# A change to a kernel

A Trainium2 kernel in raw Bass. Each change is traced through the code before it is run; then its result is given, and at the end why.

## The inputs

From the reference program:

~~~python
D_MODEL = 1024
BATCH = 1
SEQ = 512
DEPTH = 1
D_BRANCH = 512
N_BRANCHES = 3
EPS = 1e-6
GMLP_CHUNK = 128
GMLP_GROUPS = 4
GMLP_GDIM = D_BRANCH // GMLP_GROUPS
GLA_HEADS = 4
GLA_DK = D_BRANCH // 2 // GLA_HEADS
GLA_DV = D_BRANCH // GLA_HEADS
GLA_GATE_RANK = 16
GLA_GATE_TAU = 16.0
GLA_CHUNK = 64
DSA_HEADS = 4
DSA_HDIM = D_BRANCH // DSA_HEADS
DSA_IDX_HEADS = 4
DSA_IDX_DIM = 64
DSA_QBLOCK = 128
DSA_TOPK_MAX = 256
N_BUCKETS = 32
MAX_DISTANCE = 128
N_GROUPS = 4
EXPERTS_PER_GROUP = 4
N_EXPERTS = N_GROUPS * EXPERTS_PER_GROUP
D_EXPERT = 256
TOPK_IN_GROUP = 2
IN_SIZES = (
    D_BRANCH, D_BRANCH,
    GLA_HEADS * GLA_DK, GLA_HEADS * GLA_DK,
    GLA_HEADS * GLA_DV, GLA_HEADS * GLA_DV,
    GLA_GATE_RANK,
    DSA_HEADS * DSA_HDIM, DSA_HEADS * DSA_HDIM, DSA_HEADS * DSA_HDIM,
    DSA_IDX_HEADS * DSA_IDX_DIM, DSA_IDX_DIM, DSA_IDX_HEADS,
    N_BRANCHES * D_MODEL,
)
N_IN = sum(IN_SIZES)
MIX_WIDTH = D_MODEL
HEAD_DIM = 64
NSA_HEADS = 8
CONV_K = 3
def setup_inputs(seed=0):
    out = dict(first_inputs(seed))
    for name, value in second_inputs(seed + 1).items():
        if name != "x":
            out[name + "_2"] = value
    return out
def setup_inputs(seed=0):
    import zlib
    import numpy as np
    out = dict(_drawn_inputs(seed))
    spreads = {}
    factors = {'gmlp_ln_g': 5.03,
     'gmlp_ln_b': 32.152,
     'gmlp_b_s': 3.288,
     'gla_b_gate': 6.562,
     'gla_norm_g': 3.509,
     'dsa_qnorm_g': 8.0,
     'dsa_knorm_g': 8.0,
     'rel_bias': 2.714,
     'b_branch_gate': 4.902,
     'b_group': 49.258,
     'b_router': 55.357}
    for name, (base, spread) in spreads.items():
        noise = np.random.default_rng([zlib.crc32(name.encode()), seed]).standard_normal(out[name].shape)
        drawn = base * np.exp(spread * noise) if base else spread * noise
        out[name] = __import__('jax').numpy.asarray(drawn.astype(out[name].dtype))
    for name, factor in factors.items():
        out[name] = (out[name] * factor).astype(out[name].dtype)
    return out
~~~

## The kernel

This version passes the check below. Parts that the changes do not touch are left out, as marked.

~~~python
from contextlib import ExitStack
import numpy as np
import concourse.bass as bass
from concourse import mybir
from concourse.alu_op_type import AluOpType as ALU
ACT = mybir.ActivationFunctionType
F32 = mybir.dt.float32
F32R = mybir.dt.float32r
U32 = mybir.dt.uint32
I32 = mybir.dt.int32
AX = mybir.AxisListType
P = 128
# ... lines 13 to 23 left out
BANKS = 6
# ... lines 25 to 34 left out
CONST = {"ident": 128, "ones": 128, "causal": 128, "noadm": 128, "band": 128, "levels": 8 * 128, "cmpmask": ST * 32,
# ... lines 36 to 44 left out
CON, NCONST = offsets(CONST)
# ... lines 46 to 56 left out
NPIECES = sum(n for _, n in STREAM)
KIND = []
for _name, _n in STREAM:
    for _ in range(_n):
        KIND.append("mod" if _name.startswith("mod") else "split")
MOE_AT = sum(n for name, n in STREAM[:[name for name, _ in STREAM].index("moe0")])
# ... lines 63 to 82 left out
for _n, _piece in enumerate((t, j) for t in PAIR_TASKS for j in range(MOE_PIECES)):
    ORDER.append(_piece)
    for _ in range(GAPS.get(_n, 0)):
# ... lines 86 to 113 left out
def build(nc, stream, xT, memT, cols_d, rows_d, const_d, wsT, gate2_d, relT, onehot, router_d,
          cw1_d, cw2_d, peT, out):
    ctx = ExitStack()
    with ctx:
        sems = {}
        def sem(name):
            if name not in sems:
                sems[name] = ctx.enter_context(nc.semaphore("s_" + name))
            return sems[name]
        def sb(name, shape, dt=F32):
            return ctx.enter_context(nc.sbuf_tensor("b_" + name, shape, dt))
# ... lines 125 to 133 left out
        con = sb("con", [P, NCONST])
# ... lines 135 to 145 left out
        ps = ctx.enter_context(nc.psum_tensor("ps", [P, BANKS + 2, 512], F32))
# ... lines 147 to 159 left out
        ident = con[:, CON["ident"]:CON["ident"] + P]
        ones = con[:, CON["ones"]:CON["ones"] + P]
        causal = con[:, CON["causal"]:CON["causal"] + P]
        noadm = con[:, CON["noadm"]:CON["noadm"] + P]
        band = con[:, CON["band"]:CON["band"] + P]
        levelmask = tiles(con[:, CON["levels"]:CON["levels"] + LEVELS * P], LEVELS)
        cmpmask = tiles(con[:, CON["cmpmask"]:CON["cmpmask"] + ST * 32], ST)
# ... lines 167 to 183 left out
        rstds = [rstd, ar(8192, 512), ps[:, 7, :]]
        summand = ps[:, 6, :]
# ... lines 186 to 207 left out
        qs = tiles(ar(2048, 1024), 2)
# ... lines 209 to 258 left out
        def route(name, n=4):
            at_ = CON["route"] + ROUTE[name]
            return con[:, at_:at_ + n]
# ... lines 262 to 313 left out
        bank_groups = {"main": list(range(BANKS)), "out": [BANKS, BANKS + 1], "side": [], "logits": [], "turned": []}
        turn = {group: 0 for group in bank_groups}
        released_by = {}
# ... lines 317 to 350 left out
            return KD * m + (min(KD, 3 * part) if m < 12 and CONV_UNITS[m] == 3 else 4 * part)
        CONV_END = conv_over(11)
        HALVES = 4
        OUT_FROM = CONV_END + 2
        def out_half_steps_by(i):
            return max(0, 4 * HALVES * (i - OUT_FROM + 1) // (len(units2) + ULAG + 1 - OUT_FROM))
        def out_half_over(m):
            return min(i for i in range(len(units2) + ULAG + 1) if out_half_steps_by(i) >= 4 * m + 4)
        last_job = {"dsa": {job[1]: i for i, job in enumerate(jobs1)}}
        TLAG = 3
        def heads(ap):
            return ap[:, :, 0:P].rearrange("p g (j n) -> p g j n", j=4)[:, :, :, 0:NCMP]
        def acts_by(t, e):
            return sum(TASK_BLOCKS[u] for u, _ in ACTS[:ACTS.index((t, e)) + 1])
        def staged_by(t, h):
            return sum(TASK_BLOCKS[u] for u, _ in STAGES[:STAGES.index((t, h)) + 1])
        RSTDS_BY_N0 = 1 + 4 + 8 + 1
        TURNED_BEHIND = {(0, 1): (1, (0, 1)), (0, 2): (1, (2,)), (0, 3): (1, (3,)),
                         (1, 1): (2, (0,)), (1, 3): (2, (1,)), (1, 5): (2, (2,)), (1, 7): (2, (3,)),
                         (1, 10): (4, (0,)), (1, 11): (4, (1,)), (2, 1): (4, (2,)), (2, 3): (4, (3,)),
                         (2, 5): (3, (0,)), (2, 7): (3, (1,)), (2, 9): (3, (2,)), (2, 11): (3, (3,))}
        Y_BEHIND = {9: (0, 1), 10: (2, 3, 4), 11: (5, 6, 7)}
        SLOT_ORDER = [0, 1, 2, 4, 3]
        block = ctx.enter_context(nc.Block())
        @block.tensor
        def _(pe):
            def open_bank(key, frees, group="main", times=1, by=None):
                b = bank_groups[group][turn[group] % len(bank_groups[group])]
                turn[group] += 1
                if b in released_by:
                    pe.wait_ge(sem(released_by[b][0]), released_by[b][1])
                if by is None:
                    by = handed[frees] = handed.get(frees, 0) + times
                released_by[b] = frees, by
                bank_of[key] = b
                return ps[:, b, :]
            def open_pair(key, frees, group, times=1):
                b = bank_groups[group][turn[group] % len(bank_groups[group])]
                turn[group] += 1
                for one in (b, b + 1):
                    if one in released_by:
                        pe.wait_ge(sem(released_by[one][0]), released_by[one][1])
                handed[frees] = handed.get(frees, 0) + times
                for one in (b, b + 1):
                    released_by[one] = frees, handed[frees]
                bank_of[key] = b
                return ps[:, b:b + 2, :]
            def share_banks(**groups):
# ... lines 399 to 404 stand in the diff
            def weight_tile():
                if here["tile"] == PIECE:
                    here["tile"] = 0
                    here["piece"] += 1
                if here["tile"] % PART == 0:
                    split_part(here["tile"] // PART)
                n, slot = here["tile"], here["piece"] % SPLIT_SLOTS
                here["tile"] += 1
                return slot, n * P
            def piece_over(ins, *keys):
                mark(ins, *keys)
                piece_end.append(marks[0])
            def three(o, ahi_, alo_, bhi_, blo_, start, stop):
                pe.matmul(o, ahi_, bhi_, start=start, stop=False)
                pe.matmul(o, ahi_, blo_, start=False, stop=False)
                return pe.matmul(o, alo_, bhi_, start=False, stop=stop)
            def linear(key, outs, nk, hi, lo, k0, frees, split_key=None, n=S, ready=0, behind=None):
                outs = list(outs)
                if split_key and 2 * nk == PIECE:
                    here["piece"] += 1
                    slot = here["piece"] % SPLIT_SLOTS
                    o = [open_bank((key, m), frees(m) if callable(frees) else frees) for m in outs[:2]]
                    for k in range(nk):
                        if k >= ready:
                            pe.wait_ge(sem("lo"), SPLITS[split_key] + k - ready + 1)
                        for i in range(2):
                            if (i * nk + k) % PART == 0:
                                split_part((i * nk + k) // PART)
                            c = (i * nk + k) * P
                            ins = three(o[i][:, 0:n], whi[:, slot, c:c + P], wlo[:, slot, c:c + P],
                                        hi[:, k0 + k, 0:n], lo[:, k0 + k, 0:n], k == 0, k == nk - 1)
                            if k == nk - 1:
                                (piece_over if i else mark)(ins, (key, outs[i]))
                    if behind:
                        behind(outs[1])
                    outs, split_key = outs[2:], None
                for m in outs:
                    o = open_bank((key, m), frees(m) if callable(frees) else frees)
                    for k in range(nk):
                        if split_key and m == outs[0]:
                            pe.wait_ge(sem("lo"), SPLITS[split_key] + k + 1)
                        slot, c = weight_tile()
                        ins = three(o[:, 0:n], whi[:, slot, c:c + P], wlo[:, slot, c:c + P],
                                    hi[:, k0 + k, 0:n], lo[:, k0 + k, 0:n], k == 0, k == nk - 1)
                        keys = [(key, m)] if k == nk - 1 else []
                        if here["tile"] == PIECE:
                            piece_over(ins, *keys)
                        elif keys:
# ... lines 453 to 483 left out
            def norm_sum(key, n, width=S, group="main"):
                o = open_bank(key, "mean_square_read", group)
                for k in range(n):
                    pe.wait_ge(sem("squares"), len(squares) + 1)
                    ins = pe.matmul(o[:, 0:width], ones, sq[len(squares) % 2][:, 0:width],
# ... lines 489 to 491 left out
            def linear_summed(outs, tile_of, hi, lo, split_key, sum_key, ahead=None, added=False):
# ... lines 493 to 500 left out
                for k in range(KD):
                    if ahead and k + 2 < KD:
                        ahead(k + 2)
                    pe.wait_ge(sem("lo"), SPLITS[split_key] + k + 1)
                    for i, (key, _) in enumerate(outs):
                        n, t = tile_of(k, i)
                        here["piece"] = first + n
                        if t % PART == 0:
                            split_part(t // PART)
                        slot, c = (first + n) % SPLIT_SLOTS, t * P
                        ins = three(o[key], whi[:, slot, c:c + P], wlo[:, slot, c:c + P],
                                    hi[:, k, :], lo[:, k, :], k == 0, k == KD - 1)
                        used[n] = used.get(n, 0) + 1
                        keys = [key] if k == KD - 1 else []
                        if used[n] == PIECE:
                            piece_over(ins, *keys)
                        elif keys:
                            mark(ins, *keys)
                    if added:
                        continue
                    pe.wait_ge(sem("squares"), len(squares) + 1)
                    ins = pe.matmul(total, ones, sq[len(squares) % 2], start=k == 0, stop=k == KD - 1)
                    mark(ins, *([sum_key] if k == KD - 1 else []))
                    squares.append(marks[0])
                if added:
                    norm_product(sum_key, KD)
            def by_tiles(k, i):
                return i // 2, (i % 2) * KD + k
            def by_rows(k, i):
                return k // 4, (k % 4) * 4 + i
            def norm_product(key, n, group="main"):
                square_base[key] = len(squares), adds[0]
                assert len(squares) % 2 == 0 and n % 2 == 0
                adds[0] += n - 2
                o = open_bank(key, "mean_square_read", group)
                pe.wait_ge(sem("squares_added"), adds[0])
                pe.matmul(o[:, :], ones, square_at(key, 0), start=True, stop=False)
                pe.wait_ge(sem("squares"), len(squares) + n)
                mark(pe.matmul(o[:, :], ones, square_at(key, n - 1), start=False, stop=True), key)
                squares.extend([marks[0]] * n)
            def mod_products(lo_, hi_):
                for n in range(lo_, hi_):
                    pe.wait_ge(sem("mod_used"), 2 * n + 2)
                    o = open_bank(("mod", n), "mod_read")
                    for m in range(4):
                        ins = pe.matmul(o[:, m:m + 1], accmod(n)[:, m * P:(m + 1) * P], ones[:, 0:1],
                                        start=True, stop=True)
                    mark(ins, ("mod", n))
            pe.wait_ge(sem("const_in"), 16)
# ... lines 550 to 555 stand in the diff
                o = open_bank(("vec", i), "vec_read")
                mark(pe.matmul(o[0:12, 0:n], Yf[0:33, 2048:2060], Yf[0:33, 2060 + c0:2060 + c0 + n],
                               start=True, stop=True), ("vec", i))
            linear("au", range(4), KD, hhi, hlo, 0, "gelu_u")
            linear("gqk", range(2), KD, hhi, hlo, 0, "gla_qk")
            mod_products(4, 5)
            linear("gqk", range(2, 4), KD, hhi, hlo, 0, "gla_qk")
# ... lines 563 to 568 stand in the diff
            pe.wait_ge(sem("gate2_in"), 16)
            for a in range(2):
                o = open_bank(("z", a), "z_read")
                mark(pe.matmul(o[:, 0:S], g2[:, a * P:(a + 1) * P], misc[0:16, :], start=True, stop=True), ("z", a))
            o = open_bank("iw", "iw_read")
            for T in range(ST):
                ins = pe.transpose(o[:, T * P:(T + 1) * P], misc[:, T * P:(T + 1) * P], ident)
            mark(ins, "iw")
            linear_tokens("gv", 512, hhi, hlo, "gla_v")
            mod_products(8, 10)
            for g in range(4):
                if g == 0:
                    pe.wait_ge(sem("ln_done"), 4)
                    pe.wait_ge(sem("spatial_masked"), 1)
                o = open_bank(("mix", g), "mix_read")
                for c in range(ST):
                    ins = pe.matmul(o[:, c * P:(c + 1) * P], gv_[:, c, g * P:(g + 1) * P], wsm[:, g, :],
                                    start=True, stop=True)
                mark(ins, ("mix", g))
            def merge(n, hi, lo, k0, split_key, between=()):
                step = dict(between)
                for half in range(2):
                    m = 4 * half
                    for i in (0, 2):
                        linear(("gate", n), range(m + i, m + i + 2), KD, hhi, hlo, 0, "gate_read")
                        if (half, i) in step:
                            step[half, i]()
                    if half == 0:
                        pe.wait_ge(sem("lo"), SPLITS[split_key] + 4)
                    linear(("up", n), range(m, m + 4), 4, hi, lo, k0, "up_read")
                    if (half, 4) in step:
                        step[half, 4]()
            def attn_of(h, c):
                at_ = ((h % 2) * 8 + 2 * c + h // 2) * P
                return attn[:, at_:at_ + P]
            def level(lv):
                if lv < LEVELS - 1:
                    pe.wait_ge(sem("level_scaled"), 2 * (lv + 1))
                qk_q, qk_k = (qs, ksc) if lv < LEVELS - 1 else (qg, kg)
                for n in range(4):
                    o = open_bank(("level", lv, n), "level_read")
                    r = slice(64 * (n % 2), 64 * (n % 2) + 64)
                    for i in range(4):
                        cs = slice((2 * (n // 2) + i // 2) * P, (2 * (n // 2) + i // 2 + 1) * P)
                        ins = pe.matmul(o[:, i * P:(i + 1) * P], qk_k[r, i % 2, cs], qk_q[r, i % 2, cs],
                                        start=True, stop=True)
                    mark(ins, ("level", lv, n))
            merge(0, ahi, alo, 0, "ya", {(0, 4): lambda: level(0), (1, 0): lambda: level(1), (1, 2): lambda: level(2),
# ... lines 617 to 620 left out
            share_banks(main=[6, 7, 0, 1, 2, 3, 4, 5])
# ... lines 622 to 629 left out
            share_banks(main=[4, 5, 6, 7, 0, 1, 2])
# ... lines 631 to 640 left out
            share_banks(main=[0, 1, 2, 4])
            pe.wait_ge(sem("state"), 3)
            pe.wait_ge(sem("level_read"), 4 * LEVELS)
            for h in range(4):
                r = slice(64 * (h % 2), 64 * (h % 2) + 64)
                o = open_bank(("og", h), "og_read")
                for c in range(ST):
# ... lines 648 to 650 left out
                    if c:
                        ins = pe.matmul(o[:, cs], state[r, c - 1, (h // 2) * P:(h // 2 + 1) * P],
                                        qs[r, h // 2, cs], start=False, stop=True)
# ... lines 654 to 660 left out
            share_banks(side=[0, 1, 2, 4])
            index_products(1)
            share_banks(main=[5])
            linear("dk", [0], KD, hhi, hlo, 0, "dk_read")
            share_banks(main=[6, 7])
            mod_products(10, 12)
            share_banks(main=[3, 6])
# ... lines 668 to 670 left out
            share_banks(main=[7, 6, 3])
# ... lines 672 to 675 left out
            share_banks(main=[0, 1, 2, 4, 6, 3])
# ... lines 677 to 679 left out
            share_banks(main=[5, 0, 1, 2, 3, 4], side=[])
            share_banks(side=[6, 7])
            def qk_norms(h):
                norm_sum(("sum_dq", h), 1, group="side")
                norm_sum(("sum_dk", h), 1, group="side")
            merge(1, ahi, alo, 4, "yb", {(0, 0): lambda: qk_norms(0), (0, 2): lambda: qk_norms(1),
                                         (0, 4): lambda: qk_norms(2), (1, 0): lambda: qk_norms(3)})
            def attention(jobs, name, logits, values, out_key, out_open):
                outs = {}
                for i in range(len(jobs) + TLAG + 1):
                    if i < len(jobs):
                        o = open_bank((name, i), name + "_logits_read")
                        mark(logits(o, jobs[i]), (name, i))
# ... lines 693 to 709 left out
            def pair_attention(units, name, logits, values, beside=None):
                frees, times = ("mem_exp", 2) if name == "mem" else (name + "_logits_read", 1)
                for i in range(len(units) + ULAG + 1):
                    if i < len(units):
                        o = open_pair((name, i), frees, "logits", times)
                        mark(logits(o, units[i]), (name, i))
# ... lines 716 to 718 left out
                    if 0 <= n < len(units):
                        kind, T, _, nt, w = units[n]
                        pe.wait_ge(sem(name + "_probs"), n + 1)
                        o = open_pair((name + "T", n), name + "_probsT", "turned")
# ... lines 723 to 729 left out
                    if n >= 0:
# ... lines 731 to 737 left out
                        ins = values(ps[:, bank_of[key], :], units[n], probsT[name][n % len(probsT[name])])
                        mark(ins, key, (name + "V", n))
            def dsa_logits(o, job):
                _, T, h, nt, w = job
                return pe.matmul(o[:, 0:w], dq[:, h, T * P:(T + 1) * P], dk[:, h, 0:w], start=True, stop=True)
            def dsa_values(o, job, pt):
                _, T, h, nt, w = job
# ... lines 745 to 756 left out
            share_banks(main=[0, 1, 2], side=[3], rows=[4, 5, 6, 7])
            pe.wait_ge(sem("mod_read"), 12)
            o = open_bank("router_shift", "router_read", "side")
            for k in range(KD):
                ins = pe.matmul(o[:, 0:20], mod[:, 24 + k:25 + k].to_broadcast([P, P]), router[:, k, :],
                                start=k == 0, stop=k == KD - 1)
            mark(ins, "router_shift")
            def routed(k):
                if k == 0:
                    open_bank("router", "router_read", "side")
                o = ps[:, bank_of["router"], :]
# ... lines 768 to 773 left out
            def h2_turned(T, half, group):
                o = open_bank(("h2_tok", T, half), "h2_tok", group)
# ... lines 776 to 778 left out
            def routed_behind(m):
                for i in {1: (), 2: (0,), 3: (1, 2)}.get(m, (m - 1,)):
                    routed(i)
            linear("wout", range(KD), KD, hhi, hlo, 0, "wout_read", "merged", behind=routed_behind)
            square_base["sum_h2"] = len(squares), adds[0]
            adds[0] += KD - 2
            o = open_bank("sum_h2", "mean_square_read")
            pe.wait_ge(sem("squares_added"), adds[0])
            for T in range(ST):
                pe.matmul(o[:, T:T + 1], sq[0][:, T * P:(T + 1) * P], ones[:, 0:1], start=T == 0, stop=False)
            h2_turned(0, 0, "rows")
            pe.wait_ge(sem("squares"), len(squares) + KD)
            for T in range(ST):
                ins = pe.matmul(o[:, T:T + 1], square_at("sum_h2", KD - 1)[:, T * P:(T + 1) * P], ones[:, 0:1],
                                start=False, stop=T == ST - 1)
            mark(ins, "sum_h2")
            squares.extend([marks[0]] * KD)
            routed(KD - 1)
            h2_turned(0, 1, "rows")
            h2_turned(1, 0, "rows")
            share_banks(side=[2, 3])
            pe.wait_ge(sem("grouped"), 1)
            o = open_bank("counts", "counts_read", "side")
            mark(pe.matmul(o[:, 0:16], ones_r, goh_r, start=True, stop=True), "counts")
            h2_turned(1, 1, "rows")
            o = open_bank("places", "places_read", "side")
            pe.matmul(o[:, 0:16], causal_r, goh_r, start=True, stop=False)
            for T in range(ST - 1):
                ins = pe.matmul(tiles(o[:, 4 * T + 4:16], ST - 1 - T), ones_r,
                                tiles(goh_r, ST)[:, T, :].unsqueeze(1).to_broadcast([P, ST - 1 - T, 4]),
                                start=False, stop=T == ST - 2)
            mark(ins, "places")
            for T, half in ((2, 0), (2, 1), (3, 0), (3, 1)):
                h2_turned(T, half, "rows")
            def slots_filled(key, blocks, times):
                o = open_bank(key, "slots_known", "side")
                for T in range(ST):
                    pe.wait_ge(sem("in_slot"), times + T + 1)
                    for b in blocks:
                        ins = pe.matmul(o[:, 2 * b:2 * b + 2], in_slot[:, T, b * P:(b + 1) * P], token_r[:, T, :],
                                        start=b == blocks[0] and T == 0, stop=b == blocks[-1] and T == ST - 1)
                mark(ins, key)
            slots_filled("slots0", range(2), 0)
            slots_filled("slots1", range(2, SLOT_BLOCKS), ST)
            share_banks(main=[0, 1, 2, 3], turned=[4, 5, 6, 7])
            def next_piece():
                here["piece"] += 1
                return here["piece"] % SPLIT_SLOTS
# ... lines 827 to 832 stand in the diff
                else:
                    pe.wait_ge(sem("rows_gathered"), 16 * (SLOT_BLOCKS - TASK_SLOT[2]))
                for q in qs:
                    o = open_bank(("slot_h", t, q), "slot_lo", "turned", 2)
                    for k in (2 * q, 2 * q + 1):
                        for b in blocks:
                            c = (k % 2) * 2 * P + b * P
                            ins = pe.transpose(o[:, c:c + P], slot_rows[TASK_SLOT[t] + b][:, k * P:(k + 1) * P], ident)
                    mark(ins, ("slot_h", t, q))
            def act_turned(t, e):
                nb = TASK_BLOCKS[t]
                pe.wait_ge(sem("slot_act"), acts_by(t, e))
                o = open_bank(("act", t, e), "act_lo", "turned")
                for i in range(2):
                    for b in range(nb):
                        ins = pe.transpose(o[:, (i * nb + b) * P:(i * nb + b + 1) * P],
                                           act_of(t, e)[:, b, i * P:(i + 1) * P], ident)
                mark(ins, ("act", t, e))
            def y_turned(d):
                pe.wait_ge(sem("single_gathered"), 16 * (1 + ST))
                o = open_bank(("y", d), "spread_added", "side")
                for T in range(ST):
                    ins = pe.transpose(o[:, T * P:(T + 1) * P], y_tok[:, T, d * P:(d + 1) * P], ident)
                mark(ins, ("y", d))
            def spread_tile(d):
                blocks = range(TASK_BLOCKS[LAST])
                pe.wait_ge(sem("token_of"), TASK_BLOCKS[LAST])
                pe.wait_ge(sem("out_lo"), TASK_BLOCKS[LAST] * (d // 4 + 1))
                o = open_bank(("spread", d), "spread_added", "side")
                for b in blocks:
                    token_of = ahi[:, 0:4, token_cols(b)]
                    pe.matmul(o, hhi[:, d, slot_cols(LAST, b)], token_of, start=b == 0, stop=False)
                    ins = pe.matmul(o, hlo[:, d, slot_cols(LAST, b)], token_of, start=False, stop=b == blocks[-1])
                mark(ins, ("spread", d))
            def gate_up(t, j):
                blocks = range(TASK_BLOCKS[t])
                e, half = divmod(j, 2)
                slot = next_piece()
                if half == 0:
                    for b in blocks:
                        open_bank(("slot_gu", t, e, b), "slot_act", by=acts_by(t, e) - blocks[-1] + b)
                for n in range(PARTS):
                    k = 4 * half + n
                    split_part(n)
                    if e == 0:
                        pe.wait_ge(sem("slot_lo"), KD * SLOT_ORDER.index(t) + k + 1)
                    for b in blocks:
                        ins = three(ps[:, bank_of["slot_gu", t, e, b], :], hhi[:, k, slot_cols(t, b)], hlo[:, k, slot_cols(t, b)],
# ... lines 881 to 885 left out
            def down_rows(t, j):
# ... lines 887 to 895 left out
                for m in range(PARTS):
# ... lines 897 to 899 left out
                    for b in blocks:
                        ins = three(ps[:, bank_of["slot_out", t, h, b], :], ahi[:, f, slot_cols(t, b)], alo[:, f, slot_cols(t, b)],
# ... lines 902 to 912 left out
            share_banks(turned=[4, 5], side=[6, 7])
# ... lines 914 to 925 left out
            share_banks(main=[0, 1, 2, 3, 4], side=[5, 6, 7])
# ... lines 927 to 938 left out
            share_banks(main=[0, 1, 2, 3, 4, 5], side=[])
# ... lines 940 to 942 left out
            for i, src in enumerate((kc_pad, vc_pad)):
                o = tiles(open_bank(("hid", i), "chid")[:, 0:2 * (NCMP + 2)], 2)
                pe.matmul(o, ident, zeros[:, 0:1].unsqueeze(1).to_broadcast([P, 2, NCMP + 2]), start=True, stop=False)
# ... lines 946 to 971 left out
            def out_half_step(m, k):
# ... lines 973 to 977 left out
                ins = three(ps[:, bank_of["out_half", m], :], whi[:, slot, c:c + P], wlo[:, slot, c:c + P],
# ... lines 979 to 984 left out
            share_banks(main=[0, 1, 2, 3, 4, 5], side=[7])
# ... lines 986 to 1037 left out
            share_banks(logits=[0, 2], turned=[4], out=[6])
            pair_attention(units2, "nsa", nsa_logits, nsa_values, conv_beside)
            share_banks(main=[0, 1, 2, 3, 5, 6, 7, 4], side=[4])
            def wout2_half(ms, k0, split_key=None):
                for m in ms:
                    if k0 == 0 or m < HALVES:
                        open_bank(("wout2", m), "wout2_read", by=m + 1)
                    for k in range(k0, k0 + 4):
                        if split_key and m == ms[0]:
                            pe.wait_ge(sem("lo"), SPLITS[split_key] + k - k0 + 1)
                        slot, c = weight_tile()
                        ins = three(ps[:, bank_of["wout2", m], :], whi[:, slot, c:c + P], wlo[:, slot, c:c + P],
                                    ahi[:, k, :], alo[:, k, :], k == (4 if m < HALVES else 0), k == KD - 1)
                    keys = [("wout2", m)] if k == KD - 1 else []
                    if here["tile"] == PIECE:
                        piece_over(ins, *keys)
                    elif keys:
                        mark(ins, *keys)
            def mem_sums():
                o = open_bank("sum_mem", "mean_square_read", "side")
                adds[0] += 2
                pe.wait_ge(sem("squares_added"), adds[0])
                halves_ = mem_sq[:, 0:MEM], mem_sq[:, MEM:2 * MEM]
                for n in range(2):
                    pe.matmul(o[:, 0:MEM], ones, halves_[n], start=n == 0, stop=False)
                for T in range(2):
                    for n in range(2):
                        ins = pe.matmul(o[:, MEM + T:MEM + T + 1], halves_[n][:, T * P:(T + 1) * P], ones[:, 0:1],
                                        start=False, stop=T == 1 and n == 1)
                mark(ins, "sum_mem")
                squares.extend([marks[0]] * 2)
            norm_product("sum_conv", 4, "side")
            wout2_half([4], 0)
            norm_product("sum_nsa", 4, "side")
            wout2_half([5, 6, 7], 0)
            wout2_half([0, 1, 2, 3], 4, "nsa")
            share_banks(side=[5])
            mem_sums()
            wout2_half([4, 5, 6, 7], 4)
            share_banks(main=[0, 1, 2, 3, 4, 5])
            pe.wait_ge(sem("lo"), SPLITS["mem"] + KD)
            linear("memk", [0], KD, hhi, hlo, 0, "memk_read", n=MEM)
            norm_product("sum_w2", KD)
            adds[0] += 1
            linear("memk", [1], KD, hhi, hlo, 0, "memk_read", n=MEM)
            linear_tokens("memv", 256, hhi, hlo, "memv_read", nt=2)
            linear_summed([(("memq", m), "memq_read") for m in range(2)], by_tiles, ahi, alo, "n2", "sum_n2")
            def mem_logits(o, unit):
                _, T, a, nt, w = unit
                for g in range(2):
                    ins = pe.matmul(o[:, g, 0:w], mq[half(g), a, T * P:(T + 1) * P], mk[half(g), a, :],
                                    start=True, stop=True)
                return ins
            def mem_values(o, unit, pt):
                _, T, a, nt, w = unit
                for j in range(nt):
                    for g in range(2):
                        c = 64 * (2 * a + g)
# ... lines 1096 to 1110 stand in the diff
            def x_turned(i):
                half, T = divmod(i, ST)
                o = open_bank(("x_tok", i), "x_tok")
                for k in range(4):
                    ins = pe.transpose(o[:, k * P:(k + 1) * P], X[:, 4 * half + k, T * P:(T + 1) * P], ident)
                mark(ins, ("x_tok", i))
            def down(g, nt):
                first, total, waited = here["piece"] + 1, 2 * nt * 4, set()
                for half in range(2):
                    o = [open_bank((("fd", g), half * ST + T), "fd_read") for T in range(ST)]
                    rows_at = {}
                    for k in range(nt):
                        rows_at.setdefault((half * nt + k) * 4 // PIECE, []).append(k)
                    for piece, ks in rows_at.items():
                        here["piece"] = first + piece
                        slot = here["piece"] % SPLIT_SLOTS
                        for T in range(ST):
                            for k in ks:
                                t = (half * nt + k) * 4 % PIECE
                                if T == 0:
                                    split_part(t // PART)
                                    if half == 0:
                                        pe.wait_ge(sem("lo"), SPLITS[f"ffn{g}"] + k + 1)
                                ts = slice(T * P, (T + 1) * P)
                                ins = three(o[T], ahi[:, k, ts], alo[:, k, ts],
                                            whi[:, slot, t * P:t * P + 512], wlo[:, slot, t * P:t * P + 512],
                                            k == 0, k == nt - 1)
                            keys = [(("fd", g), half * ST + T)] if k == nt - 1 else []
                            if T == ST - 1 and t + 4 == PIECE:
                                piece_over(ins, *keys)
                            elif keys:
                                mark(ins, *keys)
            for m in range(0, FFN_TILES[0], 2):
                if m:
                    linear(("fg", 0), range(m, m + 2), KD, hhi, hlo, 0, "fg_read")
                    linear(("fu", 0), range(m, m + 2), KD, hhi, hlo, 0, "fu_read")
                x_turned(m)
                x_turned(m + 1)
            down(0, FFN_TILES[0])
            for g, nt in ((1, FFN_TILES[1]), (2, FFN_TILES[2])):
                for m in range(0, nt, 2):
                    linear(("fg", g), range(m, m + 2), KD, hhi, hlo, 0, "fg_read")
                    linear(("fu", g), range(m, m + 2), KD, hhi, hlo, 0, "fu_read")
                down(g, nt)
            assert here["piece"] + 1 == KIND.count("split") == len(piece_end), (here, KIND.count("split"), len(piece_end))
        def bank(key, w=512):
            return ps[:, bank_of[key], 0:w]
# ... lines 1158 to 1167 left out
        def _(act):
# ... lines 1169 to 1251 left out
            for i, (c0, n) in enumerate(((0, REV), (REV, 512), (REV + 512, 512))):
                evacuate(("vec", i), vecs[:, c0:c0 + n], "vec_read", src=ps[0:12, bank_of[("vec", i)], 0:n])
# ... lines 1254 to 1294 left out
            run(nc.scalar.activation(edec, edec, ACT.Ln, bias=ones[:, 0:1]), "softplus")
# ... lines 1296 to 1367 left out
            def attention(jobs, name, out_of):
                log_exp_table()
                for i in range(len(jobs) + TLAG + 2):
                    if 0 <= i - TLAG < len(jobs):
# ... lines 1372 to 1376 left out
                        evacuate((name + "T", n), ring[n % len(ring)][:, 0:nt * P], name + "_probsT",
                                 src=ps[:, bank_of[(name + "T", n)], 0:nt * P])
# ... lines 1379 to 1388 left out
            def pair_attention(units, name, out_of, after=None):
                log_exp_table()
                for i in range(len(units) + ULAG + 1):
                    n = i - ULAG
                    if 0 <= n < len(units):
                        kind, T, _, nt, w = units[n]
# ... lines 1395 to 1399 left out
                        evacuate((name + "T", n), ring[n % len(ring)][0:rows_, :, 0:nt * P], name + "_probsT",
                                 src=ps[0:rows_, b:b + 2, 0:nt * P])
                    if i < len(units):
                        kind, T, _, nt, w = units[i]
# ... lines 1404 to 1409 left out
                        else:
                            act.wait_ge(sem(name + "_max"), maxima_by(units, i))
                            for g in range(2):
                                src = ps[:, b + g, 0:w] if kind == "mem" else pb[:, g, 0:w]
# ... lines 1414 to 1461 left out
            def slot_hi(t, qs=range(4)):
                nb = TASK_BLOCKS[t]
                for k in (2 * q + i for q in qs for i in range(2)):
# ... lines 1465 to 1559 left out
            for i in range(2):
                finished(act, ("hid", i))
                hid = tiles(ps[:, bank_of[("hid", i)], 0:2 * (NCMP + 2)], 2)
# ... lines 1563 to 1570 left out
            evacuate("vcmp", vcmp, "vcmp_read", src=ps[0:NCMP, bank_of["vcmp"], 0:128])
# ... lines 1572 to 1602 left out
            for k in range(HALVES):
                act.wait_ge(sem("wout2_read"), k + 1)
                square_for("sum_w2", k, Y[:, k, :])
                if k == 1:
                    finished(act, "sum_mem")
                    sums = ps[:, bank_of["sum_mem"], MEM:MEM + 2]
# ... lines 1609 to 1620 left out
            for k in range(KD):
                hi_of("n2", k, ahi[:, k, :], src=X[:, k, :], ready=("res1", k + 1), gain=col("norms", 16 + k))
                squares_of(1, lambda _: X[:, k, :])
                if k == 2:
                    for T in range(2):
                        evacuate(("memv", T), mv_[:, T, :], "memv_read", w=MEM, scale=mem_rstd[:, T:T + 1])
# ... lines 1627 to 1669 left out
        def _(dve):
# ... lines 1671 to 1714 left out
            for i, (name, n) in enumerate(STREAM):
                first[name] = sum(x for _, x in STREAM[:i])
# ... lines 1717 to 1746 left out
            run(V.tensor_tensor(wsm, wsm, causal.unsqueeze(1).to_broadcast([P, 4, P]), ALU.mult), "spatial_masked")
# ... lines 1748 to 1779 left out
            def mixed(g, dst):
                finished(dve, ("mix", g))
                dve.wait_ge(sem("gelu_u"), 4)
                b_ = rows[:, ROW["b_s"] + g * P:ROW["b_s"] + (g + 1) * P].unsqueeze(1).to_broadcast([P, ST, P])
# ... lines 1784 to 1789 left out
            for n in range(8):
                c_ = slice(n * P, (n + 1) * P)
                run(V.tensor_tensor_scan(bcum[:, c_], ones, edec[:, c_], 0.0, ALU.mult, ALU.add), wait=n == 7)
# ... lines 1793 to 1803 left out
            def difference(lv):
                half = 1 << lv
                b_ = bcum.rearrange("p (n b) -> p n b", b=2 * half)
                ref = b_[:, :, half - 1:half].to_broadcast([P, 1024 // (2 * half), 2 * half])
# ... lines 1808 to 1817 left out
            for lv in range(LEVELS):
                if lv < LEVELS - 1:
# ... lines 1820 to 1823 left out
                    run(V.tensor_tensor(halves(flat(qs), lv, 1), halves(flat(qg), lv, 1), halves(edec, lv, 1), ALU.mult),
# ... lines 1825 to 1829 left out
                if lv == LEVELS - 1:
                    dve.wait_ge(sem("decay"), LEVELS)
                    run(V.tensor_tensor(flat(qs), flat(qg), edec, ALU.mult))
                    b_ = bcum.rearrange("p (n b) -> p n b", b=P)
                    run(V.tensor_tensor(edec.rearrange("p (n b) -> p n b", b=P), b_[:, :, P - 1:P].to_broadcast([P, 8, P]), b_,
# ... lines 1835 to 1837 left out
                for n in range(4):
# ... lines 1839 to 1841 left out
                    if 2 <= lv < LEVELS - 1:
                        nb = P >> (lv + 1)
                        mask = halves(mask, lv, 1).unsqueeze(1).to_broadcast([P, 4, nb, 1 << lv])
                        dst, new = (halves(t, lv, 1).rearrange("p (h n) b -> p h n b", h=4) for t in (dst, new))
                    else:
                        mask = mask.unsqueeze(1).to_broadcast([P, 4, P])
# ... lines 1848 to 1899 left out
            def select(T):
# ... lines 1901 to 1907 left out
                run(V.tensor_tensor_scan(cu, ones[:, 0:1].to_broadcast([P, w]), eq_, 0.0, ALU.mult, ALU.add))
# ... lines 1909 to 1962 left out
            def dsa_bias(job, o, pb):
                _, T, h, nt, w = job
# ... lines 1965 to 1986 left out
            for k in range(KD):
# ... lines 1988 to 1992 left out
                if k == 1:
                    run(V.tensor_tensor_scan(count_up, ones[:, 0:1].to_broadcast([P, SLOTS]),
                                             ones[:, 0:1].to_broadcast([P, SLOTS]), 0.0, ALU.mult, ALU.add))
                    run(V.tensor_copy(token_r, route("token").unsqueeze(2).to_broadcast([P, ST, 2])))
                    run(V.tensor_copy(ones_r, ones))
# ... lines 1998 to 2003 left out
            bias_ = scol[:, 0:20].unsqueeze(1).to_broadcast([P, ST, 20])
            run(V.tensor_tensor(lg, tiles(bank("router", 128), ST)[:, :, 0:20],
                                tok_rstd.unsqueeze(2).to_broadcast([P, ST, 20]), ALU.mult), "router_read")
            run(V.tensor_tensor(lg, lg, bias_, ALU.add))
            r1 = small[:, 448:452].unsqueeze(2)
            r2 = small[:, 452:456].unsqueeze(2)
# ... lines 2010 to 2012 left out
            run(V.tensor_tensor(t16, lg[:, :, 0:4], r1.to_broadcast([P, ST, 4]), ALU.is_equal))
            run(V.tensor_tensor(t16, t16, route("first").unsqueeze(1).to_broadcast([P, ST, 4]), ALU.mult))
            run(V.tensor_reduce(small[:, 452:456], t16, AX.X, ALU.max))
            run(V.tensor_tensor(tiles(goh_r, ST), t16, r2.to_broadcast([P, ST, 4]), ALU.is_equal), "grouped")
            run(V.tensor_tensor(goh, t16, r2.to_broadcast([P, ST, 4]), ALU.is_equal))
            run(V.tensor_tensor(gl_e, lg[:, :, 0:4], r1.to_broadcast([P, ST, 4]), ALU.subtract), "route_max")
# ... lines 2019 to 2022 left out
            def across(t, n=4):
                return t.unsqueeze(1).to_broadcast([P, n, 4])
            def down(t, n=4):
                return t.unsqueeze(2).to_broadcast([P, n, 4])
            def of_group(g):
                dst = sel if g == 0 else t16
                run(V.tensor_tensor(dst, lg[:, :, 4 + 4 * g:8 + 4 * g], goh[:, :, g:g + 1].to_broadcast([P, ST, 4]),
# ... lines 2030 to 2039 left out
            run(V.tensor_tensor(scol[:, 53:55], most.to_broadcast([P, 2]), route("bounds", 2), ALU.is_gt))
# ... lines 2041 to 2043 left out
            run(V.tensor_tensor(picked, ranked16.unsqueeze(1).to_broadcast([P, 3, 4, 4]),
                                by_rank.unsqueeze(2).to_broadcast([P, 3, 4, 4]), ALU.mult))
# ... lines 2046 to 2062 left out
            def first_of(dst, src, best):
                run(V.tensor_tensor(dst, src, best.to_broadcast([P, ST, 4]), ALU.is_equal))
                run(V.tensor_tensor(dst, dst, route("first").unsqueeze(1).to_broadcast([P, ST, 4]), ALU.mult))
                run(V.tensor_reduce(small[:, 460:464], dst, AX.X, ALU.max))
                run(V.tensor_tensor(dst, dst, small[:, 460:464].unsqueeze(2).to_broadcast([P, ST, 4]), ALU.is_equal))
# ... lines 2068 to 2089 left out
            def weighed():
# ... lines 2091 to 2099 left out
                run(V.tensor_tensor(e1, e1, w1_.unsqueeze(2).to_broadcast([P, ST, 4]), ALU.mult))
                run(V.tensor_tensor(e2, e2, dif.unsqueeze(2).to_broadcast([P, ST, 4]), ALU.mult))
                run(V.tensor_tensor(e1, e1, e2, ALU.add), "combined")
            def slot_lo(t, qs=range(4)):
                nb = TASK_BLOCKS[t]
                cols_ = slice(TASK_COL[t], TASK_COL[t] + nb * P)
                for k in (2 * q + i for q in qs for i in range(2)):
# ... lines 2107 to 2194 left out
            for pad in (kc_pad, vc_pad):
                for at_, half_ in ((0, 0), (16 + S, PIECE // 2)):
                    run(V.tensor_copy(pad[:, :, at_:at_ + 16:2],
                                      pe_s[:, half_:half_ + PIECE // 2].unsqueeze(1).to_broadcast([P, 2, PIECE // 2])), "pads")
# ... lines 2199 to 2237 left out
            def nsa_bias(unit, lg, pb):
# ... lines 2239 to 2244 left out
                elif far:
                    run(V.tensor_tensor(pb[:, :, 0:far], lg[:, :, 0:far],
                                        near[:, :, 0:1].to_broadcast([P, 2, far]), ALU.add), "step", False)
# ... lines 2248 to 2257 left out
            def pair_attention(units, name, bias_of=None, gate_of=None, after=None):
# ... lines 2259 to 2262 left out
                def spread(t):
                    return per_head(t).unsqueeze(3).to_broadcast(eight)
                for i in range(len(units) + 1):
                    if i < len(units):
                        kind, T, _, nt, w = units[i]
# ... lines 2268 to 2272 left out
                        lg = ps[:, b:b + 2, :]
# ... lines 2274 to 2282 left out
                    if i:
                        n = i - 1
                        kind1, T1, _, nt1, w1 = units[n]
                        st1, pb1 = ustat[:, n % 4, :], ring[n % len(ring)]
                        dve.wait_ge(sem(name + "_exp"), exps_by(units, n))
                        if kind1 == "cmp":
                            pv = heads(pb1)
                            mask = cmpmask[:, T1, 0:NCMP].unsqueeze(1).unsqueeze(1).to_broadcast(eight)
# ... lines 2291 to 2354 left out
            for m in range(2):
                finished(dve, ("memk", m))
                run(V.tensor_tensor(mk[:, m, :], bank(("memk", m), MEM), rstd[:, 0:MEM], ALU.mult), "memk_read")
# ... lines 2358 to 2429 left out
        def _(pool):
# ... lines 2431 to 2495 left out
        def _(sp):
# ... lines 2497 to 2505 left out
            for i, kind in enumerate(KIND):
                if i == RAW_SLOTS:
                    sp.dma_start(con[:, 0:2 * P], const_d[:, 0:2 * P]).then_inc(sem("const_in"), 16)
# ... lines 2509 to 2512 left out
                if i == 3 * RAW_SLOTS + 2:
                    sp.dma_start(Yf[0:33, 2048:2060], relT).then_inc(sem("tables_in"), 16)
                    sp.dma_start(Yf[0:33, 2060:2060 + VEC], onehot).then_inc(sem("tables_in"), 16)
                    sp.dma_start(con[:, 2 * P:], const_d[:, 2 * P:]).then_inc(sem("masks_in"), 16)
# ... lines 2517 to 2563 left out
def constants():
# ... lines 2565 to 2569 left out
    put("ones", np.ones((P, P)))
# ... lines 2571 to 2599 left out
def layout(x):
# ... lines 2601 to 2654 left out
    all_tiles = np.concatenate([t for name, _ in STREAM for t in parts[name]], 0)
# ... lines 2656 to 2698 left out
~~~

## The check

Each version is built for the chip and then run in the instruction-level simulator with its race detector on. The run must end, and the outputs must be finite and agree with the reference within bounds. A version can fail by a data race, a semaphore race, a deadlock, NaN or inf, wrong values, a read of memory that it has not written, or a refusal by the build. The simulator fills memory that was never written with NaN and refuses most reads of bytes that still belong to an earlier tile.

## Change 1, to the kernel above

~~~diff
--- before.py
+++ after.py
@@ -399,6 +399,13 @@
                 bank_groups.update(groups)
                 for group in groups:
                     turn[group] = 0
+            def awake(n, group="main"):
+                b = bank_groups[group][turn[group] % len(bank_groups[group])]
+                if b in released_by:
+                    pe.wait_ge(sem(released_by[b][0]), released_by[b][1])
+                pair = con[:, 0:2 * P].unsqueeze(1).to_broadcast([P, 2, 2 * P])
+                for _ in range(n):
+                    pe.matmul(ps[:, b, :], ones, pair, start=True, stop=True)
             def split_part(part):
                 name, n = SPLIT_BY[here["piece"]][part]
                 pe.wait_ge(sem(name), n)
@@ -550,6 +557,7 @@
             mod_products(0, 2)
             norm_sum("sum_h1", KD)
             mod_products(2, 4)
+            awake(7)
             linear_tokens("av", 512, hhi, hlo, "gelu_v", "h1")
             pe.wait_ge(sem("tables_in"), 16 * 2)
             for i, (c0, n) in enumerate(((0, REV), (REV, 512), (REV + 512, 512))):
@@ -563,6 +571,7 @@
             mod_products(5, 6)
             linear("misc", range(2), KD, hhi, hlo, 0, "misc_read")
             mod_products(6, 7)
+            awake(5)
             linear("misc", range(2, 4), KD, hhi, hlo, 0, "misc_read")
             mod_products(7, 8)
             pe.wait_ge(sem("misc_read"), 4)
@@ -827,6 +836,8 @@
             def slots_turned(t, qs=range(4)):
                 blocks = range(TASK_BLOCKS[t])
                 if t == 0:
+                    if 0 in qs:
+                        awake(11, "turned")
                     pe.wait_ge(sem("first_gathered"), 16 * TASK_BLOCKS[0])
                 elif t == 1:
                     pe.wait_ge(sem("single_gathered"), 16)
@@ -1096,15 +1107,17 @@
                         ins = pe.matmul(o[half(g), a * P:(a + 1) * P], mv_[:, j, c:c + 64], pt[:, g, j * P:(j + 1) * P],
                                         start=j == 0, stop=j == nt - 1)
                 return ins
+            share_banks(logits=[0, 2], turned=[4], out=[6, 7])
+            pe.wait_ge(sem("memv_read"), 2)
+            awake(6, "turned")
+            pe.wait_ge(sem("memk_read"), 2)
             pe.wait_ge(sem("memq_read"), 2)
-            pe.wait_ge(sem("memk_read"), 2)
-            pe.wait_ge(sem("memv_read"), 2)
-            share_banks(logits=[0, 2], turned=[4], out=[6, 7])
             pair_attention(units3, "mem", mem_logits, mem_values)
             share_banks(main=[0, 1, 2, 3, 4, 5])
             pe.wait_ge(sem("lo"), SPLITS["mo"] + ST)
             linear("memo", range(KD), 2, ahi, alo, 0, "memo_read")
             norm_product("sum_mo", KD)
+            awake(9)
             linear_summed([((("fg", 0), 0), "fg_read"), ((("fg", 0), 1), "fg_read"),
                            ((("fu", 0), 0), "fu_read"), ((("fu", 0), 1), "fu_read")], by_tiles, hhi, hlo, "n4", "sum_n4",
                           added=True)
~~~

### Trace

1. The diff, hunk by hunk.
 - `awake(n, group)` is new. It takes the group's next bank without advancing `turn`, waits on `released_by[b]`, and issues n matmuls into `ps[:, b, :]` from `ones` and a broadcast of `con[:, 0:256]`.
 - `awake(7)` stands between `mod_products(2, 4)` and `linear_tokens("av", ...)`, in group main.
 - `awake(5)` stands between `mod_products(6, 7)` and `linear("misc", range(2, 4), ...)`.
 - `awake(11, "turned")` stands before the `first_gathered` wait in `slots_turned`, for t == 0 and 0 in qs.
 - Before the mem attention, `share_banks` moves ahead of the waits, the waits become memv, memk, memq, and `awake(6, "turned")` stands after the first.
 - `awake(9)` stands between `norm_product("sum_mo", KD)` and the fg/fu `linear_summed`.

2. Operands. `CONST` begins `"ident": 128, "ones": 128`, and `sp.dma_start(con[:, 0:2 * P], ...)` fills columns 0 to 255, incrementing `const_in`. The tensor block has `pe.wait_ge(sem("const_in"), 16)` ahead of `mod_products(0, 2)`, so it precedes all five calls. Would `awake(7)` read constants that have not arrived, since `masks_in` comes later? That DMA writes `con[:, 2 * P:]`, which starts at column 256; neither operand reaches it. NaN cannot enter here.

3. Legality. `con` is F32, so stationary and moving match. The stationary operand is [128, 128]. The moving one is [128, 2, 256] with a zero step in the middle, 512 columns; the output is 512 fp32 columns, 2048 bytes, exactly one bank. The Trainium skill's PSUM page allows one matmul output of at most one bank. Does a 3-D moving operand against a 2-D output fit the builder? `spread_tile` passes `ahi[:, 0:4, token_cols(b)]`, also 3-D, into the 2-D `o`. A zero-step moving operand appears in `zeros[:, 0:1].unsqueeze(1).to_broadcast(...)`. The operands have forms that this builder takes.

4. The first call. Main is banks 0 to 5. mod 0 and 1 take banks 0 and 1, `sum_h1` takes 2, mod 2 and 3 take 3 and 4, so `awake` gets bank 5. If no earlier opener stands in the omitted lines, `released_by` has no entry and no wait is issued. Could another engine hold scratch there? The scratch in PSUM that is printed is `summand = ps[:, 6, :]` and `ps[:, 7, :]`, outside main at this point. Bank 5 is then opened by the PE for its own products. `linear_tokens` itself is omitted, but its output goes through the same group and `awake` leaves `turn` unchanged.

5. The `awake(5)` call. Its bank carries the release pair that the next `open_bank` would wait for. With `nk` = KD and no `split_key`, `linear("misc", range(2, 4), ...)` begins with `open_bank`, so the same semaphore and value are waited on immediately anyway. Counting av as 4 banks (5, 0, 1, 2), vec 3, 4, 5, au 0 to 3, gqk 4, 5, mod 4 in 0, gqk 1, 2, mod 5 in 3, misc 4, 5, mod 6 in 0, the bank is 1, freed by a `gla_qk` count. No product is live in it after that wait.

6. Accumulation bits. Each dummy product has `start=True` and leaves the bits of all 512 columns set, plus finite junk. Would a later group add onto that junk? The next user of the bank is `linear` (`k == 0` as start), `linear_tokens` (body omitted), a transpose, or `linear_summed` (`k == 0`). The PSUM page says a first matmul with the flag clears the whole bank in the quadrants written and overwrites; transposes overwrite too. The printed users do not inherit the junk. No accumulation is open in the chosen bank, since its earlier group has been marked and read.

7. Ordering against later readers. The dummies have no increment. Could an evacuation of the reused bank meet a dummy still in flight? The tensor engine page says matmuls start and complete in program order, and the reader waits on the mark of a later PE instruction in that bank. That mark covers all the dummies. `marks`, `squares`, `piece_end`, `handed` and `here` are not touched, so every wait count elsewhere keeps its value.

8. The slots call. `share_banks(main=[0, 1, 2, 3], turned=[4, 5, 6, 7])` resets turned to bank 4. Eight `h2_turned` calls on `rows=[4, 5, 6, 7]` give bank 4 to the first and the fifth, so its release is `h2_tok` at 5 if each frees once. Previously this wait came behind `first_gathered`; is bank 4 perhaps read by something ordered only by the gather? The rows round already reuses bank 4 after its own `h2_tok` count without any gather wait, so that count is the reader's release. The call positions of `slots_turned` are omitted; at any position `released_by[b]` names the last opener. No PE instruction stood between the two waits, so putting one first cannot starve the evacuator of PE work.

9. The mem call. Main restarts at 0: memk 0 in bank 0, `sum_w2` in 1, memk 1 in 2, memv in 3 and 4, memq in 5 and 0, the sum after that, taking one bank per memv block and the memq banks first. Bank 4 thus holds `("memv", 1)`. Is it overwritten before ACT reads it? ACT evacuates it with `evacuate(("memv", T), ..., "memv_read", ...)`, and the PE waits `memv_read` ≥ 2 first, then on the bank's release as well. The other banks may still await memk or memq readers, but the dummy writes bank 4 alone, and a different bank does not collide.

10. The moved waits there. All three are kept, in another order, with no increment from the PE between them. `mem_logits` still comes after both memk and memq, and `share_banks` only edits build-time tables. ACT's memv evacuation sits at k == 2 of the n2 loop; it needs `sum_mem` and the memv products, already issued by the PE. There is no cycle.

11. The `awake(9)` call. After `share_banks(main=[0..5])` eight memo outputs take 0 to 5, 0, 1; `sum_mo` takes 2; the dummy takes bank 3, freed by `memo_read` at 4 by this count. Can that stall? `sum_mo` has already waited for squares of all KD tiles, so the early memo reads lie on that same path. Opening lines of `linear_summed` are omitted; its first main opening gets bank 3 with the same wait.

12. Weighing. The riskiest access is the bank 4 write before the mem attention, with memk and memq possibly unread; `pe.wait_ge(sem("memv_read"), 2)` and the `released_by[b]` wait in `awake` close it. No wait is lost, no count moves, and no result depends on the dummies. The remainder is the omitted bodies of `linear_tokens`, `linear_summed` and `mark`. The expectation is that the version passes.

Verdict before the run: it passes the check (chance of passing: 92 in 100).

### Result

The version passed the check.

## Why change 1 passed

A near version read memory that it had not written, or went out of bounds:

~~~text
RuntimeError: Attempt to read data for sbuf tensor b_con (id: 15) accessed memory that's partially uninitialized
~~~

From that version to this one:

~~~diff
--- before.py
+++ after.py
@@ -404,6 +404,7 @@
                 if b in released_by:
                     pe.wait_ge(sem(released_by[b][0]), released_by[b][1])
+                pair = con[:, 0:2 * P].unsqueeze(1).to_broadcast([P, 2, 2 * P])
                 for _ in range(n):
-                    pe.matmul(ps[:, b, :], ones, con[:, 0:512], start=True, stop=True)
+                    pe.matmul(ps[:, b, :], ones, pair, start=True, stop=True)
             def split_part(part):
                 name, n = SPLIT_BY[here["piece"]][part]
~~~

The easiest place to break is the first call, `awake(7)`, which runs before the `tables_in` wait. By then the printed lines guarantee only `pe.wait_ge(sem("const_in"), 16)`, paired with `sp.dma_start(con[:, 0:2 * P], ...)`: columns 0 to 255, `ident` and `ones`. The remaining columns come by `sp.dma_start(con[:, 2 * P:], ...)` on `masks_in`.

The line that keeps it right is `pair = con[:, 0:2 * P].unsqueeze(1).to_broadcast([P, 2, 2 * P])`. It repeats 256 loaded columns to make 512. The near version streamed `con[:, 0:512]`, whose columns 256 to 511 (`causal`, `noadm`) belong to the second DMA. The message names `b_con` as partially uninitialized, which matches half loaded, half not. It names no instruction, so `awake(7)` is the likely reader.

The deciding rule comes from the code and the message: a wait on one DMA does not cover the bytes that a later DMA writes. The dummy outputs are harmless because `awake` waits on `released_by[b]`, leaves `turn` alone, and the printed products that reuse a bank start with `k == 0`. The Trainium skill's PSUM page says `first_mm` clears the bank's bits in the written quadrants and overwrites. A run on the chip is not run.

The trace in hindsight. The forecast was right. Step 2 decided it: `const_in` covers columns 0 to 255, and both operands stay inside them. The near run fits the column 256 boundary, though its message names no column.

Step 6 is unsupported in "transposes overwrite too", which it sets beside what the PSUM page says. That page says only of transposes of 1- or 2-byte elements that they never accumulate; the turned tiles here are likely fp32, and their flag is not printed. The bank counts in steps 4, 5, 8, 9 and 11 recount as stated.

Step 4 assumed no earlier opener in left-out lines, and steps 6, 9 and 11 relied on the unprinted parts of `linear_tokens` and `linear_summed`. The pass settles, for the simulator, the builder's acceptance of the broadcast operand and the reordered memv, memk and memq waits.

To carry over. When filler matmuls are added early in a kernel whose constants arrive by several DMAs, check that every column of each operand lies within the DMA already waited for. A zero-step broadcast can supply the width without reaching columns still in flight.
